# A change to a kernel

A Trainium2 kernel in Tile for eight cores. Each change is traced through the code before it is run; then its result is given, and at the end why.

## The inputs

From the reference program:

~~~python
D_MODEL = 2048
BATCH = 1
SEQ = 512
DEPTH = 1
HEAD_DIM = 128
D_MIX = D_MODEL
D_CONV = D_MIX // 4
D_FOX = (3 * D_MIX) // 8
D_NSA = D_MIX - D_CONV - D_FOX
H_FOX = D_FOX // HEAD_DIM
H_NSA = D_NSA // HEAD_DIM
NSA_KV_HEADS = 2
NSA_GROUP = H_NSA // NSA_KV_HEADS
NSA_KV_DIM = NSA_KV_HEADS * HEAD_DIM
CONV_WIDTH = 3
Q_BLOCK = 128
CMP_LEN = 32
CMP_STRIDE = 16
CMP_HIDDEN = 256
SEL_LEN = 64
SEL_TOPK = 16
WINDOW = 512
REL_BUCKETS = 32
REL_MAX_DIST = 128
NORM_EPS = 1e-6
NEG_BIG = -1e30
FORCED_SCORE = 1e4
N_IN = 4 * D_CONV + 4 * D_FOX + H_FOX + 2 * D_NSA + 6 * NSA_KV_DIM + 3 * H_NSA
kernel_name = "hybrid_conv_fox_nsa_trunk"
_drawn_inputs = setup_float32
def setup_float32(seed: int = 0) -> dict:
    key = jax.random.key(0)
    ks = jax.random.split(key, 18)
    f32 = jnp.float32
    def nrm(k, shape, sc):
        return jax.random.normal(k, shape, f32) * sc
    flat_cmp = CMP_LEN * HEAD_DIM
    return {
        'x': nrm(ks[0], (BATCH, SEQ, D_MODEL), 1.0),
        'c': nrm(ks[1], (BATCH, D_MODEL), 1.0),
        'w_ada': nrm(ks[2], (DEPTH, D_MODEL, 3 * D_MODEL), 0.5 * D_MODEL ** -0.5),
        'b_ada': nrm(ks[3], (DEPTH, 3 * D_MODEL), 0.02),
        'pre_norm': 1.0 + nrm(ks[4], (DEPTH, D_MODEL), 0.05),
        'post_norm': 1.0 + nrm(ks[5], (DEPTH, D_MODEL), 0.05),
        'w_in': nrm(ks[6], (DEPTH, D_MODEL, N_IN), D_MODEL ** -0.5),
        'b_forget': jax.random.uniform(ks[7], (DEPTH, H_FOX), f32, 1.0, 4.0),
        'conv_w': nrm(ks[8], (DEPTH, CONV_WIDTH, D_CONV), CONV_WIDTH ** -0.5),
        'cmp_pe_k': nrm(ks[9], (DEPTH, CMP_LEN, HEAD_DIM), 0.5),
        'cmp_w1_k': nrm(ks[10], (DEPTH, flat_cmp, CMP_HIDDEN), flat_cmp ** -0.5),
        'cmp_w2_k': nrm(ks[11], (DEPTH, CMP_HIDDEN, HEAD_DIM), 2.0 * CMP_HIDDEN ** -0.5),
        'cmp_pe_v': nrm(ks[12], (DEPTH, CMP_LEN, HEAD_DIM), 0.5),
        'cmp_w1_v': nrm(ks[13], (DEPTH, flat_cmp, CMP_HIDDEN), flat_cmp ** -0.5),
        'cmp_w2_v': nrm(ks[14], (DEPTH, CMP_HIDDEN, HEAD_DIM), 2.0 * CMP_HIDDEN ** -0.5),
        'w_out': nrm(ks[15], (DEPTH, D_MIX, D_MODEL), D_MIX ** -0.5),
        'rel_bias': nrm(ks[16], (REL_BUCKETS, H_NSA), 0.5),
    }
def setup_float32(seed=0):
    import zlib
    import numpy as np
    out = dict(_drawn_inputs(seed))
    spreads = {}
    factors = {'post_norm': 3.658, 'cmp_pe_k': 3.112}
    for name, (base, spread) in spreads.items():
        noise = np.random.default_rng([zlib.crc32(name.encode()), seed]).standard_normal(out[name].shape)
        drawn = base * np.exp(spread * noise) if base else spread * noise
        out[name] = __import__('jax').numpy.asarray(drawn.astype(out[name].dtype))
    for name, factor in factors.items():
        out[name] = (out[name] * factor).astype(out[name].dtype)
    return out
def setup_inputs():
    return {k: jnp.asarray(v).astype(jnp.bfloat16) for k, v in setup_float32(0).items()}
~~~

## The kernel

This version passes the check below.

~~~python
import math
import numpy as np
import concourse.bass as bass
from concourse import mybir
from concourse.kernels.custom_comms.operand import DstId, remote_transfer
from concourse.libnrt import PhysicalAddress, get_dma_mask_from_physical, logical_to_physical_core_id
F32 = mybir.dt.float32
BF = mybir.dt.bfloat16
AF = mybir.ActivationFunctionType
OP = mybir.AluOpType
AX = mybir.AxisListType
GROUP = [list(range(8))]
NEG = -1.0e30
SCALE = 128 ** -0.5
def input_shard_spec():
    c8 = ("core_a", "core_b", "hbm")
    return {
        "x": (None, c8, None),
        "c": (None, c8),
        "w_ada": (None, c8, None),
        "w_out": (None, None, c8),
        "cmp_w1_k": (None, None, ("core_b", "hbm")),
        "cmp_w1_v": (None, None, ("core_b", "hbm")),
    }
ORDER = """
    fc0-11 zt0 fc12-12 zt1 S0 zm0 S1 max0 exp0 fc13-13 max1 fc14-14 zm1 fc15-15 norm0 exp1 fc16-16
    cvd0 S2 cva0 S3 norm1 S4 max2 max3 flip0 exp2 fc17-17 max4 fc18-18 pt0 norm2 mlp exp3 norm3 pv0
    S5 pb hth fc19-19 hid fc20-20 max5 snd_hid flip1 flip2 fc21-21 pt1 fc22-22 exp4 fc23-23 pt2
    fc24-24 norm4 exp5 pv1 flip3 fc25-25 pt3 fc26-26 norm5 fc27-27 ckv fc28-28 kcvc fc29-31 flip4 Sc
    cva1 cvd1 pt4 snd_cv gpart nmc pv2 Pdx pv3 gp pv4 Pc snd_gp flip5 S6 czt pt5 ymF0 czv snd_yF0
    pTc S7 PTc max6 cg0 pv5 gcol max7 exp6 pvc0 S8 ymN0 exp7 norm6 S9 max8 flip6 max9 oA0-0 exp8
    oA1-2 snd_yN0 oA3-3 snd_yC0 cg1 oA4-4 norm7 oA5-5 pt6 norm8 flip7 exp9 pv6 flip8 pt7 norm9 oA6-7
    pt8 oA8-9 ymF1 oA10-10 flip9 pv7 pt9 pv8 snd_yF1 snd_yC1 pvc1 rtab pv9 oA11-12 ymN1 oA13-15
    snd_yN1 oA16-17 ggm oA18-31 sqA0 ygA0 oB0-15 sqA1 ygA1 p2pA oB16-31 xm0-3
    sstA0 powA0 rcA0 as0_18_25 ts0_0_9 ts0_9_18 sstA1 ta0_0_9 sqB0 powA1 st0_0_9 ygB0 as0_25_32 rcA1 ta0_9_18 as1_20_28 ts1_0_8 ts1_8_15 ta1_0_8 sqB1
    ta1_8_15 ygB1 p2pB pa0_18_25 st0_9_25 pa0_25_32 st0_25_32 as1_28_32 as1_15_20 st1_0_15 sstB0 powB0 ta1_15_20 pa1_20_28 rcB0 st1_15_28
    dg0 my0-1 ts2_0_8 ts2_8_16 pa1_28_32 sstB1 powB1 st1_28_32 hs0 ta2_0_8 st2_0_8 rcB1 dg1 ta2_8_16 st2_8_24 hs1 st2_24_32
    my2-3 ts3_0_8 ts3_8_16 ta3_0_8 st3_0_8 hs2 st3_16_24 hs3 sa3_24_32 ta3_8_16 st3_8_16
"""
def _bucket(n):
    n = np.maximum(n, 0)
    nf = np.maximum(n, 16).astype(np.float32)
    large = 16 + (np.log(nf / np.float32(16)).astype(np.float32) / np.float32(math.log(8.0))
                  * np.float32(16)).astype(np.int32)
    return np.where(n < 16, n, np.minimum(large, 31))
def _tables():
    import ml_dtypes
    bf = ml_dtypes.bfloat16
    m = np.arange(1024)
    dist = 511 - m
    onehot = np.zeros((33, 1024), np.float32)
    b = np.where(dist >= 0, _bucket(dist), 32)
    onehot[b, m] = 1.0
    rev = np.eye(32)[::-1]
    def put(blocks):
        t = np.zeros((128, 128))
        for src, dst in blocks:
            t[32 * src:32 * src + 32, 32 * dst:32 * dst + 32] = rev
        return t
    t0 = put([(3, j) for j in range(4)])
    t1 = put([(3, 0), (3, 1)])
    for j in range(4):
        for base in (0, 32, 64):
            t0[base + j, 32 * j:32 * j + 32] = 1.0
            if j < 2:
                t1[base + 4 + j, 32 * j:32 * j + 32] = 1.0
    t2 = put([(0, 0), (0, 1), (1, 2), (1, 3)])
    t3 = put([(2, 0), (2, 1), (3, 2), (3, 3)])
    ty0 = put([(0, 2), (0, 3)])
    ty5 = put([(1, 0), (1, 1)])
    cx = put([(j, j) for j in range(4)])
    cy = put([(0, 0), (1, 1)])
    tabs = np.concatenate([t0, t1, t2, t3, ty0, ty5, cx, cy], axis=1)
    isv = np.array([[0, 0, 0], [0, 0, 0], [1, 1, 1], [1, 1, 1],
                    [0, 0, 0], [0, 0, 0], [1, 1, 0], [0, 1, 1]], np.float32)
    rows = np.arange(64)
    percore = np.zeros((8, 128, 8), np.float32)
    for r in range(8):
        q = np.where(rows < 32, 32 * r + rows, 256 + 32 * r + rows - 32)
        percore[r, 0:64, 3] = q >= 31
    percore[:, :, 0:3] = isv[:, None, :]
    percore[:, :, 4:7] = 1.0 - isv[:, None, :]
    percore[:, :, 7] = np.where(np.isin(np.arange(8), (0, 1, 4, 5)), SCALE, 1.0)[:, None]
    return onehot.astype(bf), np.eye(128).astype(bf), tabs.astype(bf), percore
def kernel(tc, ins, outs):
    nc = tc.nc
    out = outs[0]
    x = ins["x"][0]
    w_in = ins["w_in"][0]
    w_ada = ins["w_ada"][0]
    onehot_d, ident_d, tabs_d, percore_d = [nc.inline_tensor(t, name=f"tab{i}") for i, t in enumerate(_tables())]
    def after(inst, other):
        tc.add_manual_dep(inst.ins, other.ins.name,
                          mybir.DependencyInfo(mybir.DependencyClass.Sync, mybir.DependencyReason.DATA),
                          reason="dma order")
        return inst
    with (
        tc.sbuf_pool(name="const", bufs=1) as cp,
        tc.psum_pool(name="psum", bufs=1) as pp,
        tc.sbuf_pool(name="work", bufs=2) as wp,
        tc.manual_schedule(),
    ):
        def ct(shape, dt, name, tag=None):
            return cp.tile(shape, dt, name=name, tag=tag or name)
        def mm(shape, dt, name):
            return pp.tile(shape, dt, name=name, tag="mm", bufs=3)
        def ps(shape, dt, name):
            return pp.tile(shape, dt, name=name, tag="s", bufs=3)
        def pt(shape, dt, name):
            return pp.tile(shape, dt, name=name, tag="pt", bufs=2)
        modall = ct([128, 8, 32], F32, "modall")
        gateall = ct([128, 8, 16], F32, "gateall")
        xnT = ct([128, 16, 8, 64], BF, "xnT")
        wfg = ct([128, 8, 48], BF, "wfg")
        kvall = ct([128, 8, 3, 512], BF, "kvall")
        fall = ct([6, 2, 8, 32], F32, "fall")
        hidall = ct([64, 8, 62], BF, "hidall")
        qz = ct([128, 8, 192], BF, "qz")
        cv = ct([128, 8, 136], BF, "cv")
        yall = [ct([128, 16, 8, 32], BF, f"yall{i}") for i in range(2)]
        ssall = [ct([128, 9], F32, f"ssall{i}") for i in range(4)]
        xall = ct([128, 4, 2048], BF, "xall")
        ygall = xnT[:].rearrange("p k r f -> p (k r f)").rearrange("p (q r f) -> p q r f", q=4, r=8)
        dests = [modall, gateall, xnT, wfg, kvall, fall, hidall, qz, cv, *yall, *ssall, xall]
        w_v = w_in.rearrange("(k p) c -> p k c", p=128)
        wada_v = w_ada.rearrange("(k p) c -> p k c", p=128)
        with tc.collective(replica_groups=GROUP, shared_outs=[d[:] for d in dests], sems=30) as cc:
            sems = iter(cc.sems)
            def send(dst, src, pat, rearr=False):
                s = next(sems)
                kw = {"rearrange": pat} if rearr else {"repeat": pat}
                inc = cc.remote_dma_broadcast_einops(dst, src, remote_sem=s, **kw)
                cc.wait_inc(s, inc, acquire=[dst])
            def send_first(parts):
                ss = [next(sems) for _ in parts]
                for arm in tc.SwitchCoreId([mybir.EngineType.Pool]):
                    rank = arm.logical % 8
                    chip = [logical_to_physical_core_id(arm.logical - rank + r, arm.node_id_4, trn_type="TRN2") for r in range(8)]
                    pa = PhysicalAddress.from_phys(chip[0])
                    if rank > 0:
                        for s, (src, slot, _) in zip(ss, parts):
                            cc.remote_dma_fused([remote_transfer(
                                dst_ids=[DstId(rid=pa.rid, pnc=pa.pnc)], remote_sem=s.sem, src=src, dst=slot(rank),
                                dma_engine_mask=get_dma_mask_from_physical(chip[rank], chip[0]))])
                    else:
                        total = sum(get_dma_mask_from_physical(c, chip[0]).bit_count() for c in chip[1:])
                        for s, (_, _, slots) in zip(ss, parts):
                            cc.wait_inc(s, total, acquire=slots)
            def send_rows(c0):
                cols = slice(c0, c0 + 1024)
                send_first([(xo[:, cols], lambda r: xall[64 * (r % 2):64 * (r % 2) + 64, r // 2, cols], [xall[64:128, 0, cols], xall[:, 1:4, cols]])])
            xo = ct([64, 2048], BF, "xo")
            nc.sync.dma_start(out=xo[:], in_=x[:, :])
            warm = ct([1, 8], F32, "warm")
            nc.vector.memset(warm[:], 0.0)
            ident = ct([128, 128], BF, "ident")
            c2 = ct([2, 128], BF, "c2")
            nc.scalar.dma_start(out=c2[:], in_=ins["c"][0].rearrange("(k p) -> k p", p=128))
            nc.scalar.activation(warm[:], warm[:], AF.Tanh)
            nc.scalar.dma_start(out=ident[:], in_=ident_d[:, :])
            wada = ct([128, 2, 4096], BF, "wada", "big")
            for q in range(4):
                nc.sync.dma_start(out=wada[:, :, 1024 * q:1024 * q + 1024], in_=wada_v[:, :, 1024 * q:1024 * q + 1024])
            rel = ct([33, 7], BF, "rel")
            nc.vector.memset(rel[:], 0.0)
            nc.vector.memset(rel[32:33, :], NEG)
            nc.vector.memset(xall[:, 3].bitcast(F32), 0.0)
            small = ct([76, 128], BF, "small")
            pid = nc.sync.partition_id()
            pid_v = nc.vector.partition_id()
            pid_g = nc.gpsimd.partition_id()
            wkv = ct([128, 16, 384], BF, "wkv", "t5")
            off_kv = pid * 384 + 2816 + (pid // 4) * 1542
            cuts = [0, 2, 6, 11, 16]
            def load_kv(q):
                k0, k1 = cuts[q], cuts[q + 1]
                return nc.sync.dma_start(out=wkv[:, k0:k1, :], in_=w_v[:, k0:k1, bass.ds(off_kv, 384)])
            onehot = ct([33, 800], BF, "onehot")
            load_kv(0)
            load_kv(1)
            nc.sync.dma_start(out=onehot[:], in_=onehot_d[:, bass.ds(224 - pid * 32, 800)])
            th = ct([2, 128], F32, "th")
            nc.scalar.activation(th[:], c2[:], AF.Tanh, scale=0.5)
            cs = ct([2, 128], BF, "cs")
            nc.vector.scalar_tensor_tensor(cs[:], th[:], 1.0, c2[:], OP.add, OP.mult)
            bf6 = ct([6, 1], BF, "bf6")
            def small_loads():
                nc.scalar.dma_start(out=small[0:48, :], in_=ins["b_ada"][0].rearrange("(r p) -> r p", p=128))
                nc.scalar.dma_start(out=small[48:64, :], in_=ins["pre_norm"][0].rearrange("(r p) -> r p", p=128))
                nc.scalar.dma_start(out=small[64:76, :], in_=ins["conv_w"][0].rearrange("j (k p) -> (j k) p", p=128))
                nc.scalar.dma_start(out=rel[0:32, 0:6], in_=ins["rel_bias"][:, :])
                nc.scalar.dma_start(out=bf6[:], in_=ins["b_forget"].rearrange("o h -> h o"))
            neghalf = ct([128, 4], F32, "neghalf")
            nc.gpsimd.memset(neghalf[:], -0.5)
            for q in range(3):
                nc.gpsimd.memset(xall[:, q].bitcast(F32), 0.0)
            sq = ct([64, 2048], BF, "sq", "t2")
            ss = ct([64, 2], F32, "ss")
            nc.scalar.activation(sq[:, 0:1024], xo[:, 0:1024], AF.Square, accum_out=ss[:, 0:1])
            small_loads()
            nc.vector.scalar_tensor_tensor(sq[:, 1024:2048], xo[:, 1024:2048], 1.0, xo[:, 1024:2048], OP.mult, OP.mult, accum_out=ss[:, 1:2])
            ms = ct([64, 1], F32, "ms")
            nc.vector.tensor_tensor(ms[:], ss[:, 0:1], ss[:, 1:2], OP.add)
            nc.vector.tensor_scalar(ms[:], ms[:], 1.0 / 2048, 1e-6, OP.mult, OP.add)
            rs = ct([64, 1], F32, "rs")
            nc.gpsimd.tensor_tensor(rs[:], ms[:], neghalf[0:64, 0:1], OP.pow)
            pct = pt([128, 2], BF, "pct")
            nc.tensor.transpose(pct[:], cs[:], ident[0:2, 0:2])
            cT = ct([128, 2], BF, "cT")
            nc.vector.tensor_scalar(cT[:], pct[:], 0.5, None, OP.mult)
            pmod = mm([128, 32], F32, "pmod")
            def ada_mm(t0, t1):
                for t in range(t0, t1):
                    for k in range(2):
                        nc.tensor.matmul(pmod[:, t:t + 1], wada[:, k, t * 128:(t + 1) * 128], cT[:, k:k + 1],
                                         start=t == 0 and k == 0, stop=k == 1, skip_group_check=True)
            pwarm = mm([128, 512], F32, "pwarm")
            def spin(n):
                for _ in range(n):
                    nc.tensor.matmul(pwarm[:], ident[:], wada[:, 0, 0:512], start=True, stop=True)
            ada_mm(0, 16)
            xn = ct([64, 2048], BF, "xn", "t4")
            xoT = ct([128, 16, 64], BF, "xoT")
            pxt = ps([128, 16, 64], BF, "pxt")
            for q in range(2):
                nc.vector.tensor_scalar(xn[:, 1024 * q:1024 * q + 1024], xo[:, 1024 * q:1024 * q + 1024], rs[:], None, OP.mult)
                for k in range(8 * q, 8 * q + 8):
                    nc.tensor.transpose(pxt[:, k, :], xn[:, k * 128:(k + 1) * 128], ident[0:64, 0:64])
            nc.scalar.copy(xoT[:, 0:8], pxt[:, 0:8])
            nc.scalar.copy(xoT[:, 8:16], pxt[:, 8:16])
            pid_a = nc.scalar.partition_id()
            def send_x(q):
                k0, k1 = cuts[q], cuts[q + 1]
                send(xnT[:, k0:k1], xoT[:, k0:k1], "R p t f -> S p t R f")
            send_x(0)
            psm = pt([128, 76], BF, "psm")
            nc.tensor.transpose(psm[:], small[:], ident[0:76, 0:76])
            sc = ct([128, 76], F32, "sc")
            nc.vector.tensor_scalar(sc[:, 0:48], psm[:, 0:48], 0.125, None, OP.mult)
            nc.vector.tensor_copy(sc[:, 48:76], psm[:, 48:76])
            nc.vector.tensor_copy(xall[0:64, 0], xo[:])
            cw = sc[:, 64:76].rearrange("p (j k) -> p j k", j=3)
            ada_mm(16, 24)
            spin(3)
            ada_mm(24, 32)
            spin(4)
            mod = ct([128, 32], F32, "mod")
            mod_i = nc.vector.tensor_tensor(mod[:], pmod[:], sc[:, 0:32], OP.add)
            send(modall[:], mod[:], "R p f -> S p R f")
            send_x(1)
            send_x(2)
            ash = ct([128, 32], F32, "ash")
            nc.vector.tensor_reduce(ash[:], modall[:].rearrange("p r t -> p t r"), AX.X, OP.add)
            nc.vector.scalar_tensor_tensor(ash[:, 16:32], ash[:, 16:32], 1.0, sc[:, 48:64], OP.add, OP.mult)
            vb = ct([7, 800], BF, "vb")
            for hf in range(2):
                pv = ps([7, 400], F32, "pv")
                nc.tensor.matmul(pv[:], rel[:], onehot[:, hf * 400:(hf + 1) * 400], start=True, stop=True)
                nc.scalar.copy(vb[:, hf * 400:(hf + 1) * 400], pv[:])
            vd = nc.dram_tensor("vd", [7, 800], BF)
            after(load_kv(2), mod_i)
            load_kv(3)
            wfgo = ct([128, 2, 24], BF, "wfgo")
            wr = w_in.rearrange("(r j p) c -> r p j c", r=8, p=128)
            nc.sync.dma_start(out=wfgo[:, :, 0:6], in_=wr[bass.ds(pid, 1), :, :, 4352:4358].rearrange("o p j c -> (o p) j c"))
            nc.sync.dma_start(out=wfgo[:, :, 6:24], in_=wr[bass.ds(pid, 1), :, :, 7430:7448].rearrange("o p j c -> (o p) j c"))
            nc.sync.dma_start(out=vd[:, :], in_=vb[:])
            percore = ct([128, 8], F32, "percore")
            nc.sync.dma_start(out=percore[:], in_=percore_d[bass.ds(pid, 1), :, :].rearrange("o p c -> (o p) c"))
            wqz = ct([128, 16, 384], BF, "wqz")
            off_qz = pid * 384 + 2048 + ((pid + 2) // 4) * 1542 + ((pid + 2) // 8) * 12
            for q in range(2):
                nc.sync.dma_start(out=wqz[:, 8 * q:8 * q + 8, :], in_=w_v[:, 8 * q:8 * q + 8, bass.ds(off_qz, 384)])
            FX = ct([128, 768], BF, "FX")
            bx = ct([128, 2, 512], BF, "bx")
            by = ct([64, 2, 512], BF, "by")
            for a in range(2):
                o = 256 * (1 - a)
                nc.sync.dma_start(out=bx[:, a], in_=bass.AP(vd, 800 + o, [[800, 4], [1, 32], [1, 512]]))
                nc.sync.dma_start(out=by[:, a], in_=bass.AP(vd, o, [[4000, 2], [1, 32], [1, 512]]))
            nc.sync.dma_start(out=FX[96:128, 0:512], in_=bass.AP(vd, 800 * 6, [[1, 32], [1, 512]]))
            nc.sync.dma_start(out=FX[96:128, 512:768], in_=bass.AP(vd, 800 * 6 + 256, [[1, 32], [1, 256]]))
            tabs = ct([128, 8, 128], BF, "tabs")
            nc.sync.dma_start(out=tabs[:].rearrange("p a f -> p (a f)"), in_=tabs_d[:, :])
            wco = ct([128, 2, 16, 256], BF, "wco", "big")
            wcv = wco[:, 0]
            wo = wco[:, 1]
            pe = ct([64, 128], BF, "pe")
            nc.sync.dma_start(out=pe[0:32, :], in_=ins["cmp_pe_k"][0])
            nc.sync.dma_start(out=pe[32:64, :], in_=ins["cmp_pe_v"][0])
            def load_cv(q):
                return nc.sync.dma_start(out=wcv[:, 8 * q:8 * q + 8], in_=w_v[:, 8 * q:8 * q + 8, bass.ds(pid * 256, 256)])
            load_cv(0)
            w1 = ct([128, 32, 64], BF, "w1", "t1")
            w2 = ct([64, 2, 4, 128], BF, "w2")
            nc.sync.dma_start(out=w2[:, 0], in_=ins["cmp_w2_k"][0].rearrange("(r h) d -> h r d", h=64))
            nc.sync.dma_start(out=w2[:, 1], in_=ins["cmp_w2_v"][0].rearrange("(r h) d -> h r d", h=64))
            cvs = ct([128, 8, 2, 2, 34], BF, "cvs")
            nc.gpsimd.memset(cvs[:, 0, :, 0, 0:2], 0.0)
            nc.gpsimd.memset(FX[0:96, :], 0.0)
            zero6 = ct([6, 512], F32, "zero6")
            nc.gpsimd.memset(zero6[:], 0.0)
            G = ct([128, 2, 5], F32, "G")
            nc.gpsimd.memset(G[:], 1.0)
            for i in range(4):
                nc.gpsimd.memset(ssall[i][:], 1e-6)
            Gc = ct([128, 2, 2], F32, "Gc")
            nc.gpsimd.memset(Gc[:], 0.0)
            kcv = ct([128, 2, 544], BF, "kcv")
            hT = xnT[:].rearrange("p k r f -> p k (r f)")
            kvs = ct([128, 3, 512], BF, "kvs", "t4")
            pk = [mm([128, 512], F32, f"pk{t}") for t in range(3)]
            def kv_mm(k, t):
                nc.tensor.matmul(pk[t][:], wkv[:, k, t * 128:(t + 1) * 128], hT[:, k], start=k == 0, stop=k == 15)
            for k in range(16):
                shift, scale = ash[:, k:k + 1], ash[:, 16 + k:17 + k]
                if k % 4 == 3:
                    nc.scalar.activation(hT[:, k], hT[:, k], AF.Identity, bias=shift, scale=scale)
                else:
                    nc.vector.tensor_scalar(hT[:, k], hT[:, k], scale, shift, OP.mult, OP.add)
                if k == 2:
                    pace = ct([128, 1], BF, "pace")
                    nc.gpsimd.tensor_copy(pace[:], hT[:, 2, 0:1])
                    send_x(3)
                    send(wfg[:], wfgo[:].rearrange("p j c -> p (j c)"), "R p f -> S p R f")
                if k < 12:
                    for t in range(3):
                        kv_mm(k, t)
            for t in range(3):
                for k in range(12, 16):
                    kv_mm(k, t)
            how = ct([128, 16, 2, 32], BF, "how", "t2")
            for a in range(2):
                nc.gpsimd.tensor_copy(how[:, :, a], hT[:, :, bass.ds(256 * a + pid_g * 32, 32)])
            send_rows(0)
            kts = [wp.tile([128, 512], BF, name="kt", tag="kt", bufs=3) for _ in range(3)]
            nc.scalar.copy(kts[0][:], pk[0][:])
            nc.vector.tensor_copy(kts[1][:], pk[1][:])
            nc.scalar.copy(kts[2][:], pk[2][:])
            wfgk = wfg[:].rearrange("p r (j c) -> p (r j) c", j=2)
            pf = pt([6, 64], F32, "pf")
            for k in range(16):
                nc.tensor.matmul(pf[:], wfgk[:, k, 0:6], how[:, k].rearrange("p a f -> p (a f)"), start=k == 0, stop=k == 15)
            fz = ct([6, 64], F32, "fz")
            nc.vector.tensor_scalar(fz[:], pf[:], bf6[:], None, OP.add)
            fa = ct([6, 64], F32, "fa")
            nc.scalar.activation(fa[:], fz[:], AF.Abs)
            fe = ct([6, 64], F32, "fe")
            nc.scalar.activation(fe[:], fa[:], AF.Exp, scale=-1.0)
            pg = pt([64, 18], F32, "pg")
            for k in range(16):
                nc.tensor.matmul(pg[:], how[:, k].rearrange("p a f -> p (a f)"), wfgk[:, k, 6:24], start=k == 0, stop=k == 15)
            gt = ct([64, 18], F32, "gt")
            nc.scalar.activation(gt[:], pg[:], AF.Tanh, scale=0.5)
            fl = ct([6, 64], F32, "fl")
            nc.scalar.activation(fl[:], fe[:], AF.Ln, bias=1.0)
            nc.scalar.activation(warm[:], warm[:], AF.Tanh)
            qzs = ct([128, 8, 3, 2, 32], BF, "qzs", "t3")
            def kv_form(t):
                pn_ = pt([128, 512], BF, "pnat")
                for b in range(4):
                    nc.tensor.transpose(pn_[:, b * 128:(b + 1) * 128], kts[t][:, b * 128:(b + 1) * 128], ident[:])
                nc.vector.tensor_scalar(kts[t][:], kts[t][:], percore[:, 4 + t:5 + t], None, OP.mult)
                return nc.vector.scalar_tensor_tensor(kvs[:, t], pn_[:], percore[:, t:t + 1], kts[t][:], OP.mult, OP.add)
            def kv_send(t):
                send(kvall[:, :, t], kvs[:, t], "R p f -> S p R f")
            def qz_mm(pq, t, ks):
                for k in ks:
                    nc.tensor.matmul(pq[:], wqz[:, k, t * 128:(t + 1) * 128], hT[:, k], start=k == 0, stop=k == 15)
            def qz_evac(pq, t):
                v = pq[:].rearrange("p (a s f) -> p s a f", a=2, s=8)
                nc.scalar.activation(qzs[:, 0:4, t], v[:, 0:4], AF.Copy, scale=percore[:, 7:8])
                return nc.vector.tensor_scalar(qzs[:, 4:8, t], v[:, 4:8], percore[:, 7:8], None, OP.mult)
            pn = ct([128, 256], BF, "pn")
            wadag = ct([128, 2, 2048], BF, "wadag", "t5")
            pq = ps([128, 512], F32, "pq")
            qz_mm(pq, 0, range(0, 2))
            kv_form(0)
            kv_send(0)
            gs = ct([64, 18], F32, "gs")
            nc.vector.tensor_scalar(gs[:], gt[:], 0.5, 0.5, OP.mult, OP.add)
            gso = ct([64, 18], F32, "gso")
            nc.vector.tensor_scalar(gso[:], gs[:], percore[0:64, 3:4], None, OP.mult)
            fm = ct([6, 64], F32, "fm")
            nc.vector.tensor_scalar(fm[:], fz[:], 0.0, None, OP.min)
            fs = ct([6, 2, 32], F32, "fs")
            nc.vector.tensor_tensor(fs[:].rearrange("p a f -> p (a f)"), fl[:], fm[:], OP.subtract)
            send(fall[:], fs[:], "R p t f -> S p t R f")
            qz_mm(pq, 0, range(2, 8))
            kv_form(1)
            kv_send(1)
            qz_mm(pq, 0, range(8, 12))
            kv2_i = kv_form(2)
            kv_send(2)
            after(load_cv(1), kv2_i)
            qz_mm(pq, 0, range(12, 16))
            qz_evac(pq, 0)
            ppe = pt([128, 64], BF, "ppe")
            nc.tensor.transpose(ppe[:], pe[:], ident[0:64, 0:64])
            for g in range(2):
                nc.vector.tensor_copy(kcv[:, g, 512:544], ppe[:, bass.ds((pid_v // 4) * 32, 32)])
            kv = kvall[:].rearrange("p r t f -> p (r t) f")
            for a in range(2):
                rows = slice(32 * a, 32 * a + 32)
                for j, (m0, c0) in enumerate([(2, 4), (2, 5), (1, 1), (1, 2)]):
                    nc.gpsimd.tensor_copy(G[32 * j:32 * j + 32, a, m0:m0 + 3], gs[rows, c0:c0 + 13:6])
                    nc.gpsimd.tensor_copy(Gc[32 * j:32 * j + 32, a, 0:1], gso[rows, 3 + 3 * j:4 + 3 * j])
                for j in range(2):
                    nc.gpsimd.tensor_copy(Gc[32 * j:32 * j + 32, a, 1:2], gso[rows, 15 * j:15 * j + 1])
            pq = ps([128, 512], F32, "pq")
            qz_mm(pq, 1, range(16))
            cum = ct([6, 512], F32, "cum")
            nc.vector.tensor_tensor_scan(cum[:], fall[:].rearrange("p a r f -> p (a r f)"), zero6[:], 0.0, OP.add, OP.add)
            r1 = ct([6, 512], F32, "r1")
            nc.vector.tensor_copy(FX[0:6, 0:512], cum[:])
            nc.vector.tensor_tensor(r1[:], cum[:], FX[0:6, 0:512], OP.subtract)
            nc.vector.tensor_copy(FX[32:38, 0:512], r1[:])
            nc.vector.tensor_tensor(r1[:], r1[:], FX[32:38, 0:512], OP.subtract)
            nc.vector.tensor_copy(FX[64:70, 0:512], r1[:])
            nc.vector.tensor_copy(FX[0:96, 512:768], FX[0:96, 0:256])
            qz_evac(pq, 1)
            pq = ps([128, 512], F32, "pq")
            qz_mm(pq, 2, range(16))
            nc.vector.tensor_copy(kcv[:, :, 0:512], kv[:, bass.ds(12 + (pid_v // 4) * 2, 2), :])
            qz_i = qz_evac(pq, 2)
            send(qz[:], qzs[:].rearrange("p s t a f -> p s (t a f)"), "R p S f -> S p R f", rearr=True)
            send_rows(1024)
            qzv = qz[:].rearrange("p r (t f) -> p (r t) f", t=3)
            after(nc.sync.dma_start(out=w1[:], in_=ins["cmp_w1_k"][0].rearrange("(l d) h -> d l h", d=128), cond=pid < 4), qz_i)
            nc.sync.dma_start(out=w1[:], in_=ins["cmp_w1_v"][0].rearrange("(l d) h -> d l h", d=128), cond=pid >= 4)
            nc.sync.dma_start(out=wadag[:], in_=wada_v[:, :, 4096:6144])
            nc.sync.dma_start(out=pn[:], in_=ins["post_norm"][:, bass.ds(pid * 256, 256)].to_broadcast([128, 256]))
            pcs = [None, None]
            def conv_mm(n):
                t, k = divmod(n, 16)
                if k == 0:
                    pcs[t] = mm([128, 512], F32, "pc")
                nc.tensor.matmul(pcs[t][:], wcv[:, k, t * 128:(t + 1) * 128], hT[:, k], start=k == 0, stop=k == 15)
            def conv_evac_a(t):
                nc.scalar.copy(cvs[:, 0:4, t, :, 2:34], pcs[t][:].rearrange("p (a s f) -> p s a f", a=2, s=8)[:, 0:4])
            def conv_evac_v(t):
                pcv = pcs[t][:].rearrange("p (a s f) -> p a s f", a=2, s=8)
                nc.vector.tensor_copy(cvs[:, 4:8, t, :, 2:34], pcv.rearrange("p a s f -> p s a f")[:, 4:8])
                nc.vector.tensor_copy(cvs[:, 1:8, t, 0, 0:2], pcv[:, 0, 0:7, 30:32])
                nc.vector.tensor_copy(cvs[:, 1:8, t, 1, 0:2], pcv[:, 1, 0:7, 30:32])
                nc.vector.tensor_copy(cvs[:, 0, t, 1, 0:2], pcv[:, 0, 7, 30:32])
            def conv_send():
                send(cv[:], cvs[:].rearrange("p s t a f -> p s (t a f)"), "R p S f -> S p R f", rearr=True)
            cvv = cv[:].rearrange("p r (t a f) -> p (r t) a f", t=2, a=2)
            zt = ct([128, 12, 64], BF, "zt")
            sz = ct([128, 12, 64], BF, "sz")
            zin = [qzv[:, 6:12], qzv[:, 18:24]]
            def z_tanh(i):
                nc.scalar.activation(zt[:, 6 * i:6 * i + 6], zin[i], AF.Tanh, scale=0.5)
            def z_silu(i):
                nc.gpsimd.tensor_scalar(zt[:, 6 * i:6 * i + 6], zt[:, 6 * i:6 * i + 6], 0.5, 0.5, OP.mult, OP.add)
                nc.gpsimd.tensor_tensor(sz[:, 6 * i:6 * i + 6], zt[:, 6 * i:6 * i + 6], zin[i], OP.mult)
            yT = ct([128, 2, 16, 32], BF, "yT")
            units = [("f", h, 0) for h in range(6)] + [("n", h, br) for h in range(6) for br in range(2)]
            seq = [(a, i) for a in range(2) for i in range(5)]
            st = [dict() for _ in seq]
            po = [None, None]
            po_open = [False, False]
            def fx(a, w):
                return FX[:, 512:512 + w] if a == 0 else FX[:, 0:w]
            def stage_scores(n):
                a, i = seq[n]
                w = 256 if a == 0 else 512
                us = units[4 * i:4 * i + 4]
                R = 32 * len(us)
                S = st[n]["S"] = ps([128, w], F32, "S")
                first = [[(0, fx(a, w))], [(1, fx(a, w)), (4, by[:, a, 0:w])], [(2, bx[:, a, 0:w])], [(3, bx[:, a, 0:w])], [(5, by[:, a, 0:w])]][i]
                for m, (tb, mv) in enumerate(first):
                    kk = 64 if tb >= 4 else 128
                    nc.tensor.matmul(S[0:R], tabs[0:kk, tb, 0:R], mv, start=m == 0, stop=False, skip_group_check=True)
                for j, (kind, h, br) in enumerate(us):
                    q, k = (qzv[:, h], kv[:, h]) if kind == "f" else (qzv[:, 12 + h], kv[:, 16 + 4 * br + h // 3])
                    nc.tensor.matmul(S[32 * j:32 * j + 32, :], q[:, 32 * a:32 * a + 32], k[:, 0:w], start=False, stop=True,
                                     tile_position=(0, 32 * j), skip_group_check=True)
            def rows_of(n):
                return 64 if seq[n][1] == 4 else 128
            def stage_max(n):
                R = rows_of(n)
                nm = st[n]["nm"] = wp.tile([128, 1], F32, name="nm", tag="nm", bufs=4)
                nc.vector.tensor_reduce(nm[0:R], st[n]["S"][0:R], AX.X, OP.max, negate=True)
            def stage_exp(n):
                a, i = seq[n]
                R = rows_of(n)
                w = 256 if a == 0 else 512
                P = st[n]["P"] = wp.tile([128, 512], BF, name="P", tag="P", bufs=3)
                sm = st[n]["sm"] = wp.tile([128, 1], F32, name="sm", tag="sm", bufs=4)
                nc.scalar.activation(P[0:R, 0:w], st[n]["S"][0:R], AF.Exp, bias=st[n]["nm"][0:R], accum_out=sm[0:R])
            def stage_norm(n):
                a, i = seq[n]
                R = rows_of(n)
                w = 256 if a == 0 else 512
                rc = wp.tile([128, 1], F32, name="rc", tag="rc", bufs=4)
                nc.vector.reciprocal(rc[0:R], st[n]["sm"][0:R])
                P = st[n]["P"]
                nc.vector.tensor_scalar(P[0:R, 0:w], P[0:R, 0:w], rc[0:R], G[0:R, a, i:i + 1], OP.mult, OP.mult)
            def stage_flip(n):
                a, i = seq[n]
                R = rows_of(n)
                nb = 2 if a == 0 else 4
                pT = st[n]["pT"] = pt([128, 4, 128], BF, "pT")
                P = st[n]["P"]
                for b in range(nb):
                    nc.tensor.transpose(pT[:, b, 0:R], P[0:R, b * 128:(b + 1) * 128], ident[0:R, 0:R])
            def stage_pt(n):
                R = rows_of(n)
                nb = 2 if seq[n][0] == 0 else 4
                PT = st[n]["PT"] = wp.tile([128, 4, 128], BF, name="PT", tag="PT", bufs=3)
                nc.scalar.copy(PT[:, 0:nb, 0:R], st[n]["pT"][:, 0:nb, 0:R])
            def pv_mm(a, dst, lhsT, rhs):
                nc.tensor.matmul(dst, lhsT, rhs, start=not po_open[a], stop=True, skip_group_check=True)
                po_open[a] = True
            def stage_pv(n):
                a, i = seq[n]
                nb = 2 if a == 0 else 4
                PT = st[n]["PT"]
                if po[a] is None:
                    po[a] = mm([128, 12, 32], F32, f"po{a}")
                us = units[4 * i:4 * i + 4]
                for b in range(nb):
                    if i in (2, 3):
                        h = us[0][1]
                        for br in range(2):
                            pv_mm(a, po[a][:, 6 + h:8 + h], kv[:, 18 + 4 * br + h // 3, b * 128:(b + 1) * 128],
                                  PT[:, b].rearrange("p (x y f) -> p y x f", x=2, y=2)[:, br])
                    else:
                        for j, (kind, h, br) in enumerate(us):
                            vt = 6 + h if kind == "f" else 18 + 4 * br + h // 3
                            pv_mm(a, po[a][:, h if kind == "f" else 6 + h], kv[:, vt, b * 128:(b + 1) * 128], PT[:, b, 32 * j:32 * j + 32])
            def pv_cmp(a):
                for (xx, j0, h, nh) in [(0, 0, 1, 2), (0, 2, 3, 2), (1, 0, 0, 1), (1, 1, 5, 1)]:
                    pv_mm(a, po[a][:, 6 + h:6 + h + nh], vc[:, h // 3], PTc[:, a, xx, 32 * j0:32 * j0 + 32 * nh])
            def y_mul(a, h0, h1):
                nc.vector.tensor_tensor(yT[:, a, 4 + h0:4 + h1], po[a][:, h0:h1], sz[:, h0:h1, 32 * a:32 * a + 32], OP.mult)
            def y_send(a, t0, t1):
                send(yall[a][:, t0:t1], yT[:, a, t0:t1], "R p t f -> S p t R f")
            py = {}
            order = [list(range(4, 16)) + list(range(4)), list(range(4, 10)) + list(range(4)) + list(range(10, 16))]
            def out_mm(a, n):
                b, i = divmod(n, 16)
                if i == 0:
                    py[a, b] = mm([128, 256], F32, f"py{a}{b}")
                t = order[a][i]
                nc.tensor.matmul(py[a, b][:], yall[a][:, t, 4 * b:4 * b + 4].rearrange("p r f -> p (r f)"), wo[:, t],
                                 start=i == 0, stop=i == 15)
            jk = ct([128, 4, 256], BF, "jk")
            sst = [ct([128, 1], F32, f"sst{q}") for q in range(4)]
            rst = [ct([128, 1], F32, f"rst{q}") for q in range(4)]
            ov = out[0].rearrange("(q p) c -> p q c", p=128)
            ygc = ygall.rearrange("p q r f -> p q (r f)")
            def square(q):
                nc.scalar.activation(jk[:, q], py[divmod(q, 2)][:], AF.Square, scale=2048 ** -0.5, accum_out=ssall[q][:, 0:1])
            def gate_y(q):
                nc.vector.tensor_tensor(ygall[:, q, 0], py[divmod(q, 2)][:], gg[:], OP.mult)
            def send_blocks(a):
                send_first([part for q in (2 * a, 2 * a + 1) for part in (
                    (ssall[q][:, 0:1], lambda r, q=q: ssall[q][:, r:r + 1], [ssall[q][:, 1:8]]),
                    (ygall[:, q, 0], lambda r, q=q: ygall[:, q, r], [ygall[:, q, 1:8]]))])
            def add_sums(q):
                nc.vector.tensor_reduce(sst[q][:], ssall[q][:], AX.X, OP.add)
            def root(q):
                nc.scalar.activation(rst[q][:], sst[q][:], AF.Sqrt)
            def root_table():
                nc.scalar.activation(warm[:], warm[:], AF.Sqrt)
            def invert(q):
                nc.vector.reciprocal(rst[q][:], rst[q][:])
            half, dg = {}, [ct([128, 128], BF, f"dg{b}") for b in range(2)]
            def x_mm(n):
                b, j = divmod(n, 2)
                half[n] = (pt if n == 3 else ps)([128, 512], F32, f"half{n}")
                nc.tensor.matmul(half[n][:], ident[:], xall[:, 2 + b, 1024 + 512 * j:1536 + 512 * j], start=True, stop=False)
            def diag(b):
                nc.vector.tensor_scalar(dg[b][:], ident[:], rst[2 + b][:], None, OP.mult)
            def y_mm(n):
                b, j = divmod(n, 2)
                nc.tensor.matmul(half[n][:], dg[b][:], ygc[:, 2 + b, 1024 + 512 * j:1536 + 512 * j], start=False, stop=True)
            def sum_out(n):
                b, j = divmod(n, 2)
                nc.scalar.copy(xall[:, 2 + b, 1024 + 512 * j:1536 + 512 * j], half[n][:])
            def norm_scale(q, c0, c1):
                nc.vector.tensor_scalar(ygc[:, q, c0:c1], ygc[:, q, c0:c1], rst[q][:], None, OP.mult)
            def norm_scale_act(q, c0, c1):
                nc.scalar.activation(ygc[:, q, c0:c1], ygc[:, q, c0:c1], AF.Copy, scale=rst[q][:])
            def add_x(eng, q, c0, c1):
                eng.tensor_tensor(xall[:, q, c0:c1], ygc[:, q, c0:c1], xall[:, q, c0:c1], OP.add)
            def store(q, c0, c1, eng=nc.sync, eng_pid=pid):
                eng.dma_start(out=ov[:, q, c0:c1], in_=xall[:, q, c0:c1], cond=eng_pid == 0)
            cm = {}
            def mlp():
                ph = cm["ph"] = pt([64, 2, 33], F32, "ph")
                for l in range(32):
                    nc.tensor.matmul(ph[:], w1[:, l], kcv[:, :, l:l + 513:16], start=l == 0, stop=l == 31)
            pb = ct([64, 2], F32, "pb")
            hth = ct([64, 2, 31], F32, "hth")
            hb = ct([64, 2, 31], F32, "hb")
            hid = ct([64, 62], BF, "hid")
            def mlp_bias():
                nc.vector.tensor_copy(pb[:, 0:1], cm["ph"][:, 0, 32:33])
                nc.vector.tensor_scalar(pb[:, 1:2], pb[:, 0:1], 0.5, None, OP.mult)
            def mlp_tanh():
                nc.scalar.activation(hth[:], cm["ph"][:, :, 0:31], AF.Tanh, bias=pb[:, 1:2], scale=0.5)
            def mlp_hid():
                nc.vector.tensor_scalar(hb[:], cm["ph"][:, :, 0:31], pb[:, 0:1], None, OP.add)
                hid_i = nc.vector.scalar_tensor_tensor(hid[:].rearrange("p (g n) -> p g n", g=2), hth[:], 1.0, hb[:], OP.add, OP.mult)
                after(nc.sync.dma_start(out=wo, in_=ins["w_out"][0].rearrange("(k p) c -> p k c", p=128)), hid_i)
            kc = ct([128, 62], BF, "kc")
            vc = ct([31, 2, 128], BF, "vc")
            PTc = ct([31, 2, 2, 128], BF, "PTc")
            def cmp_kv():
                pkv = cm["pkv"] = pt([128, 318], F32, "pkv")
                for r in range(4):
                    nc.tensor.matmul(pkv[:, 0:62], w2[:, 0, r], hidall[:, r], start=r == 0, stop=r == 3, skip_group_check=True)
                for g in range(2):
                    for r in range(4):
                        nc.tensor.matmul(pkv[0:31, 62 + 128 * g:190 + 128 * g], hidall[:, 4 + r, g * 31:g * 31 + 31], w2[:, 1, r],
                                         start=False, stop=r == 3, skip_group_check=True)
            def cmp_copy():
                nc.vector.tensor_scalar(kc[:], cm["pkv"][:, 0:62], 0.5, None, OP.mult)
                nc.vector.tensor_scalar(vc[:].rearrange("p g d -> p (g d)"), cm["pkv"][0:31, 62:318], 0.5, None, OP.mult)
            def cmp_scores():
                Sc = cm["Sc"] = pt([128, 2, 2, 31], F32, "Sc")
                for a in range(2):
                    nc.tensor.matmul(Sc[:, a, 0], tabs[:, 6], bx[:, a, 31:512:16], start=a == 0, stop=False, skip_group_check=True)
                    nc.tensor.matmul(Sc[:, a, 1], tabs[0:64, 7], by[:, a, 31:512:16], start=False, stop=False, skip_group_check=True)
                    for xx, j, h in [(0, 0, 1), (0, 1, 2), (0, 2, 3), (0, 3, 4), (1, 0, 0), (1, 1, 5)]:
                        nc.tensor.matmul(Sc[32 * j:32 * j + 32, a, xx], qzv[:, 12 + h, 32 * a:32 * a + 32], kc[:, (h // 3) * 31:(h // 3) * 31 + 31],
                                         start=False, stop=True, tile_position=(0, 32 * j), skip_group_check=True)
            nmc = ct([128, 4], F32, "nmc")
            Pd = ct([128, 4, 31], F32, "Pd")
            smc = ct([128, 4], F32, "smc")
            Pc = ct([128, 4, 31], BF, "Pc")
            def cmp_max():
                s4 = cm["Sc"][:].rearrange("p a x n -> p (a x) n")
                nc.vector.tensor_reduce(nmc[:], s4, AX.X, OP.max)
                nc.vector.tensor_tensor(Pd[:], s4, nmc[:].unsqueeze(2).to_broadcast([128, 4, 31]), OP.subtract)
            def cmp_exp():
                nc.scalar.activation(Pd[:], Pd[:], AF.Exp)
            def cmp_norm():
                nc.vector.tensor_reduce(smc[:], Pd[:], AX.X, OP.add)
                nc.vector.reciprocal(smc[:], smc[:])
                nc.vector.tensor_tensor(smc[:], smc[:], Gc[:].rearrange("p a x -> p (a x)"), OP.mult)
                nc.vector.tensor_tensor(Pc[:], Pd[:], smc[:].unsqueeze(2).to_broadcast([128, 4, 31]), OP.mult)
            def cmp_flip():
                pTc = cm["pTc"] = pt([31, 4, 128], BF, "pTc")
                for t in range(4):
                    nc.tensor.transpose(pTc[:, t], Pc[:, t], ident[:])
            def cmp_pt():
                nc.scalar.copy(PTc[:].rearrange("p a x f -> p (a x) f"), cm["pTc"][:])
            cy = ct([128, 4, 2, 34], F32, "cy")
            cz = ct([128, 4, 2, 32], F32, "cz")
            cz2 = ct([128, 4, 2, 32], F32, "cz2")
            czt = ct([128, 4, 2, 32], F32, "czt")
            def conv_gate_t():
                nc.scalar.activation(czt[:], cvv[:, 12:16, :, 2:34], AF.Tanh, scale=0.5)
            def conv_gate_v():
                nc.vector.scalar_tensor_tensor(czt[:], czt[:], 1.0, cvv[:, 12:16, :, 2:34], OP.add, OP.mult)
                nc.vector.scalar_tensor_tensor(czt[:], czt[:], 0.5, cvv[:, 4:8, :, 2:34], OP.mult, OP.mult)
            def conv_gate(a):
                nc.gpsimd.tensor_tensor(cy[:, :, a], cvv[:, 8:12, a], cvv[:, 0:4, a], OP.mult)
                for j in range(3):
                    wj = cw[:, j, :].unsqueeze(2).to_broadcast([128, 4, 32])
                    dst = cz if j == 0 else cz2
                    nc.gpsimd.tensor_tensor(dst[:, :, a], cy[:, :, a, j:j + 32], wj, OP.mult)
                    if j:
                        nc.gpsimd.tensor_tensor(cz[:, :, a], cz[:, :, a], cz2[:, :, a], OP.add)
                nc.gpsimd.tensor_tensor(yT[:, a, 0:4], czt[:, :, a], cz[:, :, a], OP.mult)
            gg = ct([128, 256], F32, "gg")
            gd = nc.dram_tensor("gd", [2, 128], F32)
            gp = ct([128, 16], F32, "gp")
            def gate_part():
                pgc = cm["pgc"] = pt([128, 16], F32, "pgc")
                for t in range(16):
                    for k in range(2):
                        nc.tensor.matmul(pgc[:, t:t + 1], wadag[:, k, t * 128:(t + 1) * 128], cT[:, k:k + 1],
                                         start=t == 0 and k == 0, stop=k == 1, skip_group_check=True)
            def gate_bias():
                nc.vector.tensor_tensor(gp[:], cm["pgc"][:], sc[:, 32:48], OP.add)
            gcol = ct([128, 2], F32, "gcol")
            def gate_row():
                nc.vector.tensor_reduce(gcol[:], gateall[:, :, bass.ds(pid_v * 2, 2)].rearrange("p r t -> p t r"), AX.X, OP.add)
                nc.sync.dma_start(out=gd.rearrange("t p -> p t"), in_=gcol[:])
                nc.sync.dma_start(out=gg[:], in_=gd.rearrange("t p -> (t p)").unsqueeze(0).to_broadcast([128, 256]))
            def gate_norm():
                nc.gpsimd.tensor_tensor(gg[:], gg[:], pn[:], OP.mult)
            def send_y(a, t0, t1):
                return lambda: y_send(a, t0, t1)
            def y_prod(a, h0, h1):
                return lambda: y_mul(a, h0, h1)
            fns = {
                "fc": conv_mm, "cva": conv_evac_a, "cvd": conv_evac_v, "snd_cv": conv_send,
                "zt": z_tanh, "zm": z_silu,
                "S": stage_scores, "max": stage_max, "exp": stage_exp, "norm": stage_norm,
                "flip": stage_flip, "pt": stage_pt, "pv": stage_pv,
                "mlp": mlp, "pb": mlp_bias, "hth": mlp_tanh, "hid": mlp_hid,
                "snd_hid": lambda: send(hidall[:], hid[:], "R p f -> S p R f"),
                "ckv": cmp_kv, "kcvc": cmp_copy, "Sc": cmp_scores, "nmc": cmp_max, "Pdx": cmp_exp,
                "Pc": cmp_norm, "pTc": cmp_flip, "PTc": cmp_pt, "pvc": pv_cmp,
                "gpart": gate_part, "gp": gate_bias, "snd_gp": lambda: send(gateall[:], gp[:], "R p f -> S p R f"),
                "gcol": gate_row, "ggm": gate_norm,
                "ymF0": y_prod(0, 0, 6), "ymF1": y_prod(1, 0, 6), "ymN0": y_prod(0, 6, 12), "ymN1": y_prod(1, 6, 12),
                "snd_yF0": send_y(0, 4, 10), "snd_yF1": send_y(1, 4, 10), "snd_yN0": send_y(0, 10, 16),
                "snd_yN1": send_y(1, 10, 16), "snd_yC0": send_y(0, 0, 4), "snd_yC1": send_y(1, 0, 4),
                "czt": conv_gate_t, "czv": conv_gate_v, "cg": conv_gate,
                "rtab": root_table, "oA": lambda n: out_mm(0, n), "oB": lambda n: out_mm(1, n),
            }
            for key, fn in [("sq", square), ("yg", gate_y), ("sst", add_sums), ("pow", root), ("rc", invert)]:
                fns[key + "A"] = fn
                fns[key + "B"] = lambda b, fn=fn: fn(2 + b)
            fns.update({"xm": x_mm, "dg": diag, "my": y_mm, "hs": sum_out})
            steps = {"ts": norm_scale, "as": norm_scale_act, "ta": lambda *r: add_x(nc.vector, *r), "pa": lambda *r: add_x(nc.gpsimd, *r),
                     "st": store, "sa": lambda *r: store(*r, nc.scalar, pid_a)}
            fns["p2pA"], fns["p2pB"] = lambda: send_blocks(0), lambda: send_blocks(1)
            for word in ORDER.split():
                if word in fns:
                    fns[word]()
                    continue
                if "_" in word:
                    q, c0, c1 = map(int, word[2:].split("_"))
                    steps[word[:2]](q, 64 * c0, 64 * c1)
                    continue
                name = word.rstrip("0123456789-")
                lo, _, hi = word[len(name):].partition("-")
                for n in range(int(lo), int(hi or lo) + 1):
                    fns[name](n)
~~~

## The check

Each version is built for the chip and then run in the instruction-level simulator with its race detector on. The run must end, and the outputs must be finite and agree with the reference within bounds. A version can fail by a data race, a semaphore race, a deadlock, NaN or inf, wrong values, a read of memory that it has not written, or a refusal by the build. The simulator fills memory that was never written with NaN and refuses most reads of bytes that still belong to an earlier tile. Tile gives a tile its slot at its first write; tiles of one tag take their slots in the order in which the code first writes them, while other ready work may be reordered; a deadlock over slots is found when the kernel is built.

## Change 1, to the kernel above

~~~diff
--- before.py
+++ after.py
@@ -32,9 +32,9 @@
     oA1-2 snd_yN0 oA3-3 snd_yC0 cg1 oA4-4 norm7 oA5-5 pt6 norm8 flip7 exp9 pv6 flip8 pt7 norm9 oA6-7
     pt8 oA8-9 ymF1 oA10-10 flip9 pv7 pt9 pv8 snd_yF1 snd_yC1 pvc1 rtab pv9 oA11-12 ymN1 oA13-15
     snd_yN1 oA16-17 ggm oA18-31 sqA0 ygA0 oB0-15 sqA1 ygA1 p2pA oB16-31 xm0-3
-    sstA0 powA0 rcA0 as0_18_25 ts0_0_9 ts0_9_18 sstA1 ta0_0_9 sqB0 powA1 st0_0_9 ygB0 as0_25_32 rcA1 ta0_9_18 as1_20_28 ts1_0_8 ts1_8_15 ta1_0_8 sqB1
-    ta1_8_15 ygB1 p2pB pa0_18_25 st0_9_25 pa0_25_32 st0_25_32 as1_28_32 as1_15_20 st1_0_15 sstB0 powB0 ta1_15_20 pa1_20_28 rcB0 st1_15_28
-    dg0 my0-1 ts2_0_8 ts2_8_16 pa1_28_32 sstB1 powB1 st1_28_32 hs0 ta2_0_8 st2_0_8 rcB1 dg1 ta2_8_16 st2_8_24 hs1 st2_24_32
+    sstA0 powA0 rcA0 as0_18_25 ts0_0_9 ts0_9_18 sstA1 ta0_0_9 sqB0 powA1 st0_0_9 ygB0 p2p2 as0_25_32 rcA1 ta0_9_18 as1_20_32 ts1_0_8 ts1_8_15 ta1_0_8 sqB1
+    ta1_8_15 sstB0 ygB1 p2p3 pa0_18_25 st0_9_25 pa0_25_32 st0_25_32 powB0 as1_15_20 st1_0_15 rcB0 dg0 my0-1 ta1_15_20 pa1_20_28 st1_15_28
+    ts2_0_8 ts2_8_16 pa1_28_32 ta2_0_8 hs0 st1_28_32 sstB1 powB1 st2_0_8 rcB1 dg1 ta2_8_16 hs1 st2_8_24 st2_24_32
     my2-3 ts3_0_8 ts3_8_16 ta3_0_8 st3_0_8 hs2 st3_16_24 hs3 sa3_24_32 ta3_8_16 st3_8_16
 """
 def _bucket(n):
@@ -556,8 +556,8 @@
                 nc.scalar.activation(jk[:, q], py[divmod(q, 2)][:], AF.Square, scale=2048 ** -0.5, accum_out=ssall[q][:, 0:1])
             def gate_y(q):
                 nc.vector.tensor_tensor(ygall[:, q, 0], py[divmod(q, 2)][:], gg[:], OP.mult)
-            def send_blocks(a):
-                send_first([part for q in (2 * a, 2 * a + 1) for part in (
+            def send_blocks(*qs):
+                send_first([part for q in qs for part in (
                     (ssall[q][:, 0:1], lambda r, q=q: ssall[q][:, r:r + 1], [ssall[q][:, 1:8]]),
                     (ygall[:, q, 0], lambda r, q=q: ygall[:, q, r], [ygall[:, q, 1:8]]))])
             def add_sums(q):
@@ -713,7 +713,7 @@
             fns.update({"xm": x_mm, "dg": diag, "my": y_mm, "hs": sum_out})
             steps = {"ts": norm_scale, "as": norm_scale_act, "ta": lambda *r: add_x(nc.vector, *r), "pa": lambda *r: add_x(nc.gpsimd, *r),
                      "st": store, "sa": lambda *r: store(*r, nc.scalar, pid_a)}
-            fns["p2pA"], fns["p2pB"] = lambda: send_blocks(0), lambda: send_blocks(1)
+            fns.update({"p2pA": lambda: send_blocks(0, 1), "p2pB": lambda: send_blocks(2, 3), "p2p": send_blocks})
             for word in ORDER.split():
                 if word in fns:
                     fns[word]()
~~~

### Trace

1. Hunks.
 - ORDER: `p2pB` becomes `p2p2` (after `ygB0`) and `p2p3` (after `ygB1`). `as1_20_28` and `as1_28_32` merge into `as1_20_32`. `sstB0` moves ahead of `ygB1`. `powB0`, `rcB0`, `dg0`, `my0-1`, `hs0`, `hs1` and some stores move. Buffers: ssall[2..3], sst, ygall (bytes of xnT), rst, dg, half, xall.
 - `send_blocks(*qs)` takes block numbers instead of a pair index.
 - `fns` gains `"p2p": send_blocks`, and A and B are redefined.

2. Does `p2p2` reach the right function? It is not a key and has no `_`. `rstrip("0123456789-")` stops at the second `p`, giving name `p2p` and lo `"2"`, so range(2,3) calls `send_blocks(2)`. `p2p3` calls `send_blocks(3)`. `p2pA` is a key and yields q = 0, 1 as before. The `q=q` defaults remain, so late binding does no harm.

3. Semaphores, `sems=30`. Each part takes one `next(sems)`. Before: p2pA 4, p2pB 4. After: 4 + 2 + 2 = 8, and the draw order is ss2, yg2, ss3, yg3 as before. Each is waited on once by rank 0 for `total`, so no two phases share a count.

4. Can the earlier remote write hit rank 0 bytes still being read? `ygall[:, 2, r]` lies over xnT k = 8..11, which rank 0 reads as `hT` in kv, qz, conv and how. A sender must have run `ygB0`, after `oB0-15`. Those matmuls walk all 16 t of `yall[1]`, rank 0's part included. Tiles 0..3 come through `snd_yC1`, which needs cv from every core, and rank 0's `snd_cv` follows its evacuation of `fc31`. The z and query tiles cover the qz matmuls likewise; the `pf` matmuls read `how` after Pool copied it, and rank 0's send of `fs`, which is made from `pf`, follows them. All those reads precede the arrival, whichever of the two positions the send has.
 The ssall[2] memset is on rank 0's Pool, long before. It fills only its own core's tile, and the chain through rank 0's later Pool sends covers it.

5. Sender side: `p2p2` reads `ssall[2][:, 0:1]` (written by `sqB0`) and `ygall[:, 2, 0]` (by `ygB0`); both words precede it. The next writer of that source is `ts2_0_8`, columns 0..511 of block 2, i.e. slots 0 and 1. It comes after the send in traced order, so Tile sees the write-after-read on the same tile. `ygB1` writes block 3 only.

6. Does rank 0 read block 2 before arrival? `sstB0` reads ssall[2] columns 0..8; `p2p2` acquires columns 1:8 earlier. `my0-1` reads `ygc[:, 2, 1024:2048]`, slots 4..7, covered by acquire `ygall[q=2, 1:8]`. `sstB1` reads ssall[3] after `p2p3`, and `my2-3` and `ts3` come later still. On ranks above 0 the slots hold old hT and 1e-6, both finite, and `cond=eng_pid == 0` keeps them out of the output.

7. Could the queues wait in a circle? Rank 0's DVE now stops at `sstB0` until Pool passes the `p2p2` wait, with `ygB1` queued behind. That wait needs the other ranks' `ygB0` and `sqB0`; their DVE gets there past `sstA1`, which on ranks above 0 needs no arrival. Nothing there needs rank 0's tail. Pool then meets `p2p3`, which needs `ygB1`, behind `sstB0`, already released.
 - ACT: `sqB1`, `powB0`, `as1_15_20`, `hs0`, `powB1`, `hs1`.
 - DVE: `sstB0`, `ygB1`, `rcB0`, `dg0`, `ta1_15_20`, ts2, `ta2_0_8`, `sstB1`, `rcB1`, `dg1`, `ta2_8_16`.
 `rcB0` needs `powB0`; `hs0` needs `my0`, hence `dg0`; `rcB1` needs `powB1`, behind `hs0`. Every edge points forward.
 Pool's `pa` words follow `p2p3`; no send waits on them.

8. Block coverage and read-before-write in the moved words.
 - q1: `rcA1` precedes `as1_20_32`; scaled 0-8, 8-15, 15-20, 20-32; added 0-8, 8-15, 15-20, 20-28, 28-32. `st1_0_15`, `st1_15_28` and `st1_28_32` each follow their adds.
 - q2: left half by ts/ta, right half by `hs0` (16-24) and `hs1` (24-32). `st2_8_24` follows `ta2_8_16` and `hs0`; `st2_24_32` follows `hs1`. Nothing is scaled twice.
 - q0 is untouched, and q3's line is unchanged.

9. PSUM: `xm0-3` stay in place, so the tiles of tags s and pt are first written in the same order; py tiles likewise. `hs0` reads half0 while PE may write half1. The Trainium skill's PSUM page makes collisions per bank and quadrant, and two live tiles have separate banks. No new operand kind appears, and GpSimd touches no PSUM.

10. Weighing: no fault found. The riskiest new access is the earlier remote landing in `ygall[:, 2, r]`, closed by `out_mm` reading all of `yall[1]` before `gate_y(2)`; next is `sstB0` ahead of `ygB1`, closed by the acquire of `ssall[q][:, 1:8]`. A remaining doubt is the fifth switch block on Pool, whose builder internals are not printed. The forecast is a pass.

Verdict before the run: it passes the check (chance of passing: 88 in 100).

### Result

The version passed the check.

## Why change 1 passed

A near version failed with a data race:

~~~text
concourse.bass_interp.WorkerRaceCondition: Worker process crashed during simulation: 1 (exit code 1)
Worker 1 raised bass_rust.RaceCondition: Multi-core race on ssall2_118: prior op issued by core 6, current op issued by core 0 (detected on core 0)
READ(ssall2_118) without proper synchronization with prior op WRITE(ssall2_118) that updates collective_26_88 to 8, but this READ only waited on collective_26_88 >= 0.
[cut]
~~~

From that version to this one:

~~~diff
--- before.py
+++ after.py
@@ -33,6 +33,6 @@
     pt8 oA8-9 ymF1 oA10-10 flip9 pv7 pt9 pv8 snd_yF1 snd_yC1 pvc1 rtab pv9 oA11-12 ymN1 oA13-15
     snd_yN1 oA16-17 ggm oA18-31 sqA0 ygA0 oB0-15 sqA1 ygA1 p2pA oB16-31 xm0-3
-    sstA0 powA0 rcA0 as0_18_25 ts0_0_9 ts0_9_18 sstA1 ta0_0_9 sqB0 powA1 st0_0_9 ygB0 as0_25_32 rcA1 ta0_9_18 as1_20_32 ts1_0_8 ts1_8_15 ta1_0_8 sqB1
-    ta1_8_15 ygB1 sstB0 p2pB pa0_18_25 st0_9_25 pa0_25_32 st0_25_32 powB0 as1_15_20 st1_0_15 rcB0 dg0 my0-1 ta1_15_20 pa1_20_28 st1_15_28
+    sstA0 powA0 rcA0 as0_18_25 ts0_0_9 ts0_9_18 sstA1 ta0_0_9 sqB0 powA1 st0_0_9 ygB0 p2p2 as0_25_32 rcA1 ta0_9_18 as1_20_32 ts1_0_8 ts1_8_15 ta1_0_8 sqB1
+    ta1_8_15 sstB0 ygB1 p2p3 pa0_18_25 st0_9_25 pa0_25_32 st0_25_32 powB0 as1_15_20 st1_0_15 rcB0 dg0 my0-1 ta1_15_20 pa1_20_28 st1_15_28
     ts2_0_8 ts2_8_16 pa1_28_32 ta2_0_8 hs0 st1_28_32 sstB1 powB1 st2_0_8 rcB1 dg1 ta2_8_16 hs1 st2_8_24 st2_24_32
     my2-3 ts3_0_8 ts3_8_16 ta3_0_8 st3_0_8 hs2 st3_16_24 hs3 sa3_24_32 ta3_8_16 st3_8_16
@@ -557,6 +557,6 @@
             def gate_y(q):
                 nc.vector.tensor_tensor(ygall[:, q, 0], py[divmod(q, 2)][:], gg[:], OP.mult)
-            def send_blocks(a):
-                send_first([part for q in (2 * a, 2 * a + 1) for part in (
+            def send_blocks(*qs):
+                send_first([part for q in qs for part in (
                     (ssall[q][:, 0:1], lambda r, q=q: ssall[q][:, r:r + 1], [ssall[q][:, 1:8]]),
                     (ygall[:, q, 0], lambda r, q=q: ygall[:, q, r], [ygall[:, q, 1:8]]))])
@@ -714,5 +714,5 @@
             steps = {"ts": norm_scale, "as": norm_scale_act, "ta": lambda *r: add_x(nc.vector, *r), "pa": lambda *r: add_x(nc.gpsimd, *r),
                      "st": store, "sa": lambda *r: store(*r, nc.scalar, pid_a)}
-            fns["p2pA"], fns["p2pB"] = lambda: send_blocks(0), lambda: send_blocks(1)
+            fns.update({"p2pA": lambda: send_blocks(0, 1), "p2pB": lambda: send_blocks(2, 3), "p2p": send_blocks})
             for word in ORDER.split():
                 if word in fns:
~~~

`sstB0` runs `add_sums(2)`, which reduces all of `ssall[2]`. On core 0, columns 1 to 7 come from the other cores. The code and a settled tool fact decide the case: `cc.wait_inc` holds no engine here, and of the accesses of the buffers in `acquire=` only later ones wait. So the read must be written after the `send_first` call that declares the count.

In the near version the words ran `ygB1 sstB0 p2pB`. No declaration on `ssall[2]` yet stood before `sstB0`. The message says so: the read of `ssall2_118` "only waited on collective_26_88 >= 0", against core 6's write that takes it to 8. The draws fit: `send_first` takes `ssall[2]` as the 27th semaphore, index 26 counted from zero.

Here `p2p2` stands before `sstB0`, and its `wait_inc(s, total, acquire=slots)` names `ssall[q][:, 1:8]` with q = 2. `send_blocks(*qs)` and the new `"p2p"` entry make that word possible, so block 2 can go before block 3's `ygB1`. The parent kernel was protected by `p2pB` standing ahead of `sstB0`. What the missing wait would do on a chip is not run; likely a sum taken before peers' partial squares arrive.

The trace in hindsight. The forecast was right. Step 6 decided it: "`sstB0` reads ssall[2] columns 0..8; `p2p2` acquires columns 1:8 earlier".

False, step 7: "Rank 0's DVE now stops at `sstB0` until Pool passes the `p2p2` wait". `wait_inc` executes nothing on Pool; `sstB0` itself waits for the count. Likewise "Pool then meets `p2p3`, which needs `ygB1`" fails for rank 0, whose arm only declares counts; it holds for the senders. The no-circle finding stands.

Step 10 overstates one point: "`out_mm` reading all of `yall[1]` before `gate_y(2)`". `oB0-15` reads `4 * b:4 * b + 4` with b = 0, so slots 0 to 3 of every tile. Those include rank 0's part, as step 4 says, so the conclusion stands.

The counts hold on recount: 8 draws for the blocks, 30 in all, and five `send_first` calls. The pass settles step 10's doubt about the fifth switch block, for the simulator. Step 10 ranked the early landing in `ygall` above `sstB0`; the near run failed at the latter.

To carry over. When a read of a remotely written buffer is moved earlier in a Tile order, check that the `wait_inc` naming that buffer in `acquire=` is written before the read, since it orders only later accesses.
